# Reordering of engine streams at kernel start, in the MoBA query steps and around the attention pair steps, with an earlier hand-off of the first token block

A Trainium2 kernel in raw Bass, reviewed for correctness before it was run.

## The reference

~~~python
import math
import jax, jax.numpy as jnp
from jax import lax
import numpy as np
D_MODEL = 1024
BATCH = 1
SEQ = 256
DEPTH = 2
N_A_LAYERS = DEPTH // 2
N_B_LAYERS = DEPTH - N_A_LAYERS
HEAD_DIM = 64
DIFF_HEADS = D_MODEL // (2 * HEAD_DIM)
MOBA_HEADS = D_MODEL // HEAD_DIM
D_FF = 2816
ROPE_THETA = 10000.0
MOBA_BLOCK = 256
MOBA_TOPK = 3
DIFF_Q_CHUNK = 128
MOBA_Q_CHUNK = 64
FFN_RESIDUAL_SCALE = 0.5
NORM_EPS = 1e-6
kernel_name = "yoco_diffattn_moba_macaron_sandwich"
def rms_norm(x, g):
    xf = x.astype(jnp.float32)
    y = xf * lax.rsqrt(jnp.mean(xf * xf, axis=-1, keepdims=True) + NORM_EPS)
    return (y * g.astype(jnp.float32)).astype(x.dtype)
def rope_tables(seq, dim):
    pos = jnp.arange(seq, dtype=jnp.float32)
    inv_freq = 1.0 / (ROPE_THETA ** (jnp.arange(0, dim, 2, dtype=jnp.float32) / dim))
    ang = pos[:, None] * inv_freq[None, :]
    ang = jnp.concatenate([ang, ang], axis=-1)
    return jnp.cos(ang), jnp.sin(ang)
def apply_rope(x, cos, sin):
    c = cos[None, :, None, :].astype(x.dtype)
    s = sin[None, :, None, :].astype(x.dtype)
    x1, x2 = jnp.split(x, 2, axis=-1)
    rot = jnp.concatenate([-x2, x1], axis=-1)
    return x * c + rot * s
def macaron_half_ffn(x, g_pre, g_post, w_in, w_out):
    h = rms_norm(x, g_pre)
    gu = h @ w_in
    gate, up = jnp.split(gu, 2, axis=-1)
    y = (jax.nn.silu(gate) * up) @ w_out
    return x + FFN_RESIDUAL_SCALE * rms_norm(y, g_post)
def diff_attention(h, w_qkv, lam_vecs, subln, w_o, lam_init, cos, sin):
    B, S, _ = h.shape
    H, Dh = DIFF_HEADS, HEAD_DIM
    q, k, v = jnp.split(h @ w_qkv, 3, axis=-1)
    q = apply_rope(q.reshape(B, S, 2 * H, Dh), cos, sin).transpose(0, 2, 1, 3)
    k = apply_rope(k.reshape(B, S, 2 * H, Dh), cos, sin).transpose(0, 2, 1, 3)
    v = v.reshape(B, S, H, 2 * Dh).transpose(0, 2, 1, 3)
    lv = lam_vecs.astype(jnp.float32)
    lam = jnp.exp(jnp.sum(lv[0] * lv[1])) - jnp.exp(jnp.sum(lv[2] * lv[3])) + lam_init
    nq = S // DIFF_Q_CHUNK
    q_chunks = q.reshape(B, 2 * H, nq, DIFF_Q_CHUNK, Dh).transpose(2, 0, 1, 3, 4)
    kpos = jnp.arange(S)
    scale = Dh ** -0.5
    def one_chunk(args):
        c, qc = args
        qpos = c * DIFF_Q_CHUNK + jnp.arange(DIFF_Q_CHUNK)
        s = jnp.einsum('bhqd,bhkd->bhqk', qc, k).astype(jnp.float32) * scale
        s = jnp.where(kpos[None, :] <= qpos[:, None], s, -jnp.inf)
        p = jax.nn.softmax(s, axis=-1).reshape(B, H, 2, DIFF_Q_CHUNK, S)
        a = p[:, :, 0] - lam * p[:, :, 1]
        return jnp.einsum('bhqk,bhkd->bhqd', a.astype(v.dtype), v)
    o = lax.map(one_chunk, (jnp.arange(nq), q_chunks))
    o = o.transpose(1, 0, 3, 2, 4).reshape(B, S, H, 2 * Dh)
    o = rms_norm(o, subln) * (1.0 - lam_init)
    return o.reshape(B, S, D_MODEL) @ w_o
def shared_kv(x, kv_norm, kv_w, cos, sin):
    B, S, _ = x.shape
    H, Dh = MOBA_HEADS, HEAD_DIM
    k, v = jnp.split(rms_norm(x, kv_norm) @ kv_w, 2, axis=-1)
    k = apply_rope(k.reshape(B, S, H, Dh), cos, sin).transpose(0, 2, 1, 3)
    v = v.reshape(B, S, H, Dh).transpose(0, 2, 1, 3)
    nb = -(-S // MOBA_BLOCK)
    pad = nb * MOBA_BLOCK - S
    k = jnp.pad(k, ((0, 0), (0, 0), (0, pad), (0, 0)))
    v = jnp.pad(v, ((0, 0), (0, 0), (0, pad), (0, 0)))
    kb = k.reshape(B, H, nb, MOBA_BLOCK, Dh)
    vb = v.reshape(B, H, nb, MOBA_BLOCK, Dh)
    kmean = jnp.mean(kb.astype(jnp.float32), axis=3).astype(kb.dtype)
    return kb, vb, kmean
def moba_attention(h, w_q, w_o, kb, vb, kmean, cos, sin):
    B, S, _ = h.shape
    H, Dh = MOBA_HEADS, HEAD_DIM
    q = apply_rope((h @ w_q).reshape(B, S, H, Dh), cos, sin).transpose(0, 2, 1, 3)
    nb = kb.shape[2]
    topk = min(MOBA_TOPK, nb)
    nq = S // MOBA_Q_CHUNK
    q_chunks = q.reshape(B, H, nq, MOBA_Q_CHUNK, Dh).transpose(2, 0, 1, 3, 4)
    bi = jnp.arange(B)[:, None, None, None]
    hi = jnp.arange(H)[None, :, None, None]
    blk_ids = jnp.arange(nb)
    in_blk = jnp.arange(MOBA_BLOCK)
    scale = Dh ** -0.5
    def one_chunk(args):
        c, qc = args
        q0 = c * MOBA_Q_CHUNK
        qpos = q0 + jnp.arange(MOBA_Q_CHUNK)
        qblk = q0 // MOBA_BLOCK
        gate = jnp.einsum('bhqd,bhnd->bhqn', qc, kmean).astype(jnp.float32)
        gate = jnp.where(blk_ids < qblk, gate, -jnp.inf)
        _, idx = lax.top_k(gate, topk)
        valid = idx < qblk
        ksel = kb[bi, hi, idx]
        vsel = vb[bi, hi, idx]
        s_sel = jnp.einsum('bhqd,bhqjpd->bhqjp', qc, ksel).astype(jnp.float32) * scale
        s_sel = jnp.where(valid[..., None], s_sel, -jnp.inf)
        s_sel = s_sel.reshape(B, H, MOBA_Q_CHUNK, topk * MOBA_BLOCK)
        kown = lax.dynamic_index_in_dim(kb, qblk, axis=2, keepdims=False)
        vown = lax.dynamic_index_in_dim(vb, qblk, axis=2, keepdims=False)
        s_own = jnp.einsum('bhqd,bhpd->bhqp', qc, kown).astype(jnp.float32) * scale
        kpos = qblk * MOBA_BLOCK + in_blk
        s_own = jnp.where(kpos[None, :] <= qpos[:, None], s_own, -jnp.inf)
        p = jax.nn.softmax(jnp.concatenate([s_sel, s_own], axis=-1), axis=-1).astype(vb.dtype)
        p_sel = p[..., :topk * MOBA_BLOCK].reshape(B, H, MOBA_Q_CHUNK, topk, MOBA_BLOCK)
        p_own = p[..., topk * MOBA_BLOCK:]
        return (jnp.einsum('bhqjp,bhqjpd->bhqd', p_sel, vsel)
                + jnp.einsum('bhqp,bhpd->bhqd', p_own, vown))
    o = lax.map(one_chunk, (jnp.arange(nq), q_chunks))
    o = o.transpose(1, 0, 3, 2, 4).reshape(B, S, D_MODEL)
    return o @ w_o
def setup_inputs(seed: int = 0) -> dict:
    key = jax.random.key(seed)
    ks = jax.random.split(key, 16)
    f32 = jnp.float32
    nrm = lambda k, shape, s: jax.random.normal(k, shape, f32) * s
    gain = lambda k, shape: 1.0 + 0.05 * jax.random.normal(k, shape, f32)
    return {
        "x": jax.random.normal(ks[0], (BATCH, SEQ, D_MODEL), f32),
        "ffn_norm": gain(ks[1], (DEPTH, 2, 2, D_MODEL)),
        "ffn_w_in": nrm(ks[2], (DEPTH, 2, D_MODEL, 2 * D_FF), D_MODEL ** -0.5),
        "ffn_w_out": nrm(ks[3], (DEPTH, 2, D_FF, D_MODEL), D_FF ** -0.5),
        "mix_norm": gain(ks[4], (DEPTH, 2, D_MODEL)),
        "diff_w_qkv": nrm(ks[5], (N_A_LAYERS, D_MODEL, 3 * D_MODEL), D_MODEL ** -0.5),
        "diff_lambda": nrm(ks[6], (N_A_LAYERS, 4, HEAD_DIM), 0.1),
        "diff_subln": gain(ks[7], (N_A_LAYERS, 2 * HEAD_DIM)),
        "diff_w_o": nrm(ks[8], (N_A_LAYERS, D_MODEL, D_MODEL), D_MODEL ** -0.5),
        "kv_norm": gain(ks[9], (D_MODEL,)),
        "kv_w": nrm(ks[10], (D_MODEL, 2 * D_MODEL), D_MODEL ** -0.5),
        "moba_w_q": nrm(ks[11], (N_B_LAYERS, D_MODEL, D_MODEL), D_MODEL ** -0.5),
        "moba_w_o": nrm(ks[12], (N_B_LAYERS, D_MODEL, D_MODEL), D_MODEL ** -0.5),
    }
def reference(x, ffn_norm, ffn_w_in, ffn_w_out, mix_norm, diff_w_qkv, diff_lambda,
              diff_subln, diff_w_o, kv_norm, kv_w, moba_w_q, moba_w_o):
    S = x.shape[1]
    cos, sin = rope_tables(S, HEAD_DIM)
    kb = vb = kmean = None
    for l in range(DEPTH):
        if l == N_A_LAYERS:
            kb, vb, kmean = shared_kv(x, kv_norm, kv_w, cos, sin)
        x = macaron_half_ffn(x, ffn_norm[l, 0, 0], ffn_norm[l, 0, 1], ffn_w_in[l, 0], ffn_w_out[l, 0])
        h = rms_norm(x, mix_norm[l, 0])
        if l < N_A_LAYERS:
            lam_init = 0.8 - 0.6 * math.exp(-0.3 * l)
            y = diff_attention(h, diff_w_qkv[l], diff_lambda[l], diff_subln[l], diff_w_o[l],
                               lam_init, cos, sin)
        else:
            j = l - N_A_LAYERS
            y = moba_attention(h, moba_w_q[j], moba_w_o[j], kb, vb, kmean, cos, sin)
        x = x + rms_norm(y, mix_norm[l, 1])
        x = macaron_half_ffn(x, ffn_norm[l, 1, 0], ffn_norm[l, 1, 1], ffn_w_in[l, 1], ffn_w_out[l, 1])
    return x
_drawn_inputs = setup_inputs
def setup_inputs(seed=0):
    import zlib
    import numpy as np
    out = dict(_drawn_inputs(seed))
    spreads = {}
    factors = {}
    for name, (base, spread) in spreads.items():
        noise = np.random.default_rng([zlib.crc32(name.encode()), seed]).standard_normal(out[name].shape)
        drawn = base * np.exp(spread * noise) if base else spread * noise
        out[name] = __import__('jax').numpy.asarray(drawn.astype(out[name].dtype))
    for name, factor in factors.items():
        out[name] = (out[name] * factor).astype(out[name].dtype)
    return out
~~~

## The kernel before

This version passed the check below.

Parts that the change does not touch are left out, as marked.

~~~python
from contextlib import ExitStack
import concourse.bass as bass
from concourse import mybir
F32 = mybir.dt.float32
F32R = mybir.dt.float32r
BF16 = mybir.dt.bfloat16
ALU = mybir.AluOpType
ACT = mybir.ActivationFunctionType
P = 128
D = 1024
SEQ = 256
TB = SEQ // P
KT = D // P
HEAD = 64
HALF = HEAD // 2
PAIRS = D // (2 * HEAD)
D_FF = 2816
FC = 256
FSTEPS = D_FF // FC
COLS = 512
EPS = 1e-6
LAM_INIT = 0.2
FLT_MAX = 3.4028234663852886e38
SCALE = HEAD ** -0.5
ROOT_D = 32.0
assert ROOT_D ** 2 == D
FFN, DIFF, MOBA = "ffn", "diff", "moba"
PHASES = [(FFN, (0, 0), 0.5), (DIFF, 0, 1.0), (FFN, (0, 1), 0.5),
          (FFN, (1, 0), 0.5), (MOBA, 0, 1.0), (FFN, (1, 1), 0.5)]
NP = len(PHASES)
KV_PHASE = 3
COUNT = {FFN: FSTEPS, DIFF: PAIRS, MOBA: PAIRS + 2}
QUEUED = COUNT[MOBA] - PAIRS
STEPS = [COUNT[k] for k, _, _ in PHASES]
def before(per_phase):
    return [sum(per_phase(k) for k, _, _ in PHASES[:p]) for p in range(NP + 1)]
LAG = {FFN: 1, DIFF: 2, MOBA: 2 + QUEUED}
TURN0 = before(lambda k: 3 * COUNT[k] - LAG[k])
MID0 = before(lambda k: FSTEPS - 1 if k == FFN else PAIRS - 2)
GATE0 = before(lambda k: FSTEPS + 2 if k == FFN else 0)
PAIR0 = before(lambda k: 0 if k == FFN else PAIRS)
BLOCK0 = before(lambda k: 2 if k == FFN else 1)
def entry_width(kind, s):
    if kind == MOBA:
        return COLS if isinstance(s, int) and s < QUEUED else 2 * P
    return 2 * FC if kind == FFN else 3 * P
def fill_dmas(p, s, j):
    kind = PHASES[p][0]
    if (p, s) == (0, 0):
        return 2
    if j == 2:
        return 1
    return {FFN: 2, DIFF: 3, MOBA: 1 if s < QUEUED else 2}[kind]
DMAS = [fill_dmas(p, s, j) for p, (kind, _, _) in enumerate(PHASES) for s in range(STEPS[p])
        for j in range(3 if s >= LAG[kind] else 2)]
def turn_of(p, s, j):
    kind = PHASES[p][0]
    lag = LAG[kind]
# ... lines 59 to 66 left out
def build(nc, x, ffn_norm, ffn_w_in, ffn_w_out, mix_norm, diff_w_qkv, diff_lambda, diff_subln, diff_w_o,
          kv_norm, kv_w, moba_w_q, moba_w_o, rope_cos, rope_sin, out):
    with ExitStack() as ctx:
        def sb(name, shape, dt=F32):
            return ctx.enter_context(nc.sbuf_tensor(name, shape, dt))
        def psum(name, shape):
            return ctx.enter_context(nc.psum_tensor(name, shape, F32))
        def sem(name):
            return ctx.enter_context(nc.semaphore(name))
# ... lines 76 to 78 left out
        TAIL = 3
# ... lines 80 to 241 left out
        def _(sp):
# ... lines 243 to 254 left out
            def fill(p, s, j):
                turn, slot, _ = turn_of(p, s, j)
                if not isinstance(turn, int) or turn >= 3:
                    sp.wait_ge(lo_made, turn - 2)
                kind, w, _ = PHASES[p]
                for dst, src in (exit_dmas(kind, w, slot, s - LAG[kind]) if j == 2 else entry_dmas(kind, w, slot, j, s)):
                    sp.dma_start(dst, src).then_inc(w_loaded[slot], 16)
            def entry_dmas(kind, w, slot, half, s):
                k = slice(4 * half, 4 * half + 4)
# ... lines 264 to 276 left out
            def fill_first(half):
                for piece in range(2):
                    for dst, src in entry_dmas(FFN, PHASES[0][1], half, half, 0):
                        k = slice(2 * piece, 2 * piece + 2)
                        sp.dma_start(dst[:, k, :], src[:, k, :]).then_inc((first_loaded, w_loaded)[piece][half], 16)
            def exit_rows(kind, w):
                return ffn_w_out[w[0], w[1]] if kind == FFN else (diff_w_o if kind == DIFF else moba_w_o)[0]
# ... lines 284 to 327 left out
        def _(act):
            def split_hi(p, s, j):
                kind = PHASES[p][0]
                cols = exit_cols(kind) if j == 2 else 4 * entry_width(kind, s)
                turn, slot, landed = turn_of(p, s, j)
                act.wait_ge(w_loaded[slot], landed)
                if not isinstance(turn, int) or turn >= 3:
                    act.wait_ge(w_used, turn - 2)
                    act.wait_ge(lo_made, turn - 2)
                nc.scalar.activation(w_hi[:, slot, 0:cols], w_raw[:, slot, 0:cols], ACT.Copy).then_inc(hi_made, 1)
            def first_hi(half):
                for piece in range(2):
                    act.wait_ge((first_loaded, w_loaded)[piece][half], 32)
                    at = slice(piece * 2 * COLS, (piece + 1) * 2 * COLS)
                    nc.scalar.activation(w_hi[:, half, at], w_raw[:, half, at], ACT.Copy)\
                        .then_inc((first_hi_made, hi_made)[piece], 1)
            def tail_hi(p):
                act.wait_ge(tail_loaded, 16 * (p + 1))
                if p > 0:
                    act.wait_ge(y_done, 2 * p)
                nc.scalar.activation(w_hi[:, TAIL, :], w_raw[:, TAIL, :], ACT.Copy).then_inc(tail_hi_made, 1)
            def silu(p, s):
                act.wait_ge(w_used, turn_of(p, s, 1)[0] + 1)
                act.wait_ge(act_made, GATE0[p] + s + 1)
                for t in range(TB):
                    ins = nc.scalar.activation(silu_g[:, t, :], entry[:, t, 0:FC], ACT.Silu, scale=x_rs[:, t:t + 1])
                ins.then_inc(silu_made, 1)
            def silu_block(p, s, t):
                g = GATE0[p] + (0 if s == 0 else FSTEPS) + t
                if t == 0:
                    act.wait_ge(entry0_done, BLOCK0[p] + (1 if s == 0 else 2))
                else:
                    act.wait_ge(w_used, turn_of(p, s, 1)[0] + 1)
                if s == 0:
                    act.wait_ge(x_rs_made, 2 * p + t + 1)
                if g >= 2:
                    act.wait_ge(act_made, g if s > 0 else g - 1)
                nc.scalar.activation(silu_g[:, t, :], entry[:, t, 0:FC], ACT.Silu, scale=x_rs[:, t:t + 1])\
                    .then_inc(silu_made, 1)
            def middle_hi(m, cols, bank, used=None):
                act.wait_ge(m_turned, m + 1)
                if used is not None:
                    act.wait_ge(w_used, used)
                nc.scalar.activation(mT_hi[:, 0:cols // SEQ, :].rearrange("p k n -> p (k n)"), aux[:, bank, 0:cols],
                                     ACT.Copy).then_inc(mT_hi_made, 1)
            def tail_piece(buf, kind, i):
                return buf[:, :, i * P:(i + 1) * P] if kind == FFN else buf[:, i:i + 1, :]
            def tail_middle_hi(p, i):
                kind = PHASES[p][0]
                act.wait_ge(t_turned, 2 * p + i + 1)
                src = tail_bank(kind, i).rearrange("p (k n) -> p k n", k=2 if kind == FFN else 1)
                nc.scalar.activation(tail_piece(tT_hi, kind, i), src, ACT.Copy).then_inc(tT_hi_made, 1)
            def copy_q0(p, s, done):
                act.wait_ge(*done)
                act.wait_ge(x_rs_made, 2 * p + 1)
                nc.scalar.activation(q_all[:, 0, s * COLS:(s + 1) * COLS], entry[:, 0, :], ACT.Copy, scale=x_rs[:, 0:1])\
                    .then_inc(q0_copied, 1)
            def copy_qkv0(p, kind, c, done):
                q = PAIR0[p] + c
                act.wait_ge(*done)
# ... lines 388 to 402 left out
            def copy_qkT(q, banks=aux):
                act.wait_ge(qk_turned, q + 1)
                nc.scalar.activation(qkT[:].rearrange("p a n -> p (a n)"), banks[:, 0, :], ACT.Copy).then_inc(qkT_copied, 1)
            def square_o(q, kind, banks=aux):
                if kind == DIFF:
# ... lines 408 to 420 left out
            def copy_pT(q, kind, banks=aux):
                act.wait_ge(p_turned, q + 1)
                n = 1 if kind == DIFF else 2
                nc.scalar.activation(pT[:, 0:n, :], banks[:, 0:n, 0:3 * P], ACT.Copy).then_inc(pT_copied, 1)
            def square_y(p, t):
                act.wait_ge(y_done, 2 * p + t + 1)
# ... lines 427 to 444 left out
                    nc.scalar.activation(hT_hi[:, 4 * half:4 * half + 4, t * P:(t + 1) * P],
                                         turn_banks(t, half).rearrange("p (k n) -> p k n", k=4), ACT.Copy)\
                        .then_inc(hT_hi_made, 1)
            def kv_hi(i):
                t, half = i // 2, i % 2
                act.wait_ge(kv_turned, i + 1)
                nc.scalar.activation(kvT_hi[:, 4 * half:4 * half + 4, t * P:(t + 1) * P],
                                     aux[:, 1, :].rearrange("p (k n) -> p k n", k=4), ACT.Copy)\
                    .then_inc(kvT_hi_made, 1)
            first_hi(0)
            turned_hi(0, 0)
            first_hi(1)
            square_x(0, 0)
            turned_hi(0, 1)
            split_hi(0, 1, 0)
            square_x(0, 1)
            for p, (kind, w, _) in enumerate(PHASES):
                m0, q0, n, lead = MID0[p], PAIR0[p], STEPS[p], STEPS[p] - PAIRS
                if kind == FFN:
                    def exit_used(s):
                        return turn_of(p, s - 1, 2)[0] + 1
# ... lines 466 to 506 left out
                        turned_hi(p + 1, 1)
                        split_hi(p + 1, 1, 0)
                        square_x(p + 1, 1)
                else:
                    if kind == MOBA:
                        copy_q0(p, 0, (entry0_done, BLOCK0[p] + 1))
                        split_hi(p, 1, 1)
                        split_hi(p, 2, 0)
                        split_hi(p, 2, 1)
                        copy_q0(p, 1, (w_used, turn_of(p, 1, 1)[0] + 1))
                        split_hi(p, 3, 0)
                        copy_qkv0(p, kind, 0, (w_used, turn_of(p, lead, 1)[0] + 1))
                    else:
                        copy_qkv0(p, kind, 0, (entry0_done, BLOCK0[p] + 1))
                    split_hi(p, lead + 1, 1)
                    split_hi(p, lead + 2, 0)
                    if kind == DIFF:
                        act.wait_ge(lam_dot, 2)
                        nc.scalar.activation(lam_e[:], lam_e[:], ACT.Exp).then_inc(lam_exp, 1)
                    copy_qkT(q0)
                    exps(q0)
# ... lines 528 to 534 left out
                    exps(q0 + 1)
                    def pair_step(c, tail=False):
                        split_hi(p, lead + c, 0)
                        copy_qkv0(p, kind, c - 1, (w_used, turn_of(p, lead + c - 1, 1)[0] + 1))
# ... lines 539 to 544 left out
                        middle_hi(m0 + c - 2, SEQ, 1, turn_of(p, lead + c - 1, 2)[0] + 1)
                        copy_qkT(q0 + c - 1)
                        exps(q0 + c - 1)
                    with nc.scalar.Fori(3, PAIRS - 1) as c:
                        pair_step(c)
                    last = PAIRS - 1
                    pair_step(last, tail=True)
                    copy_qkv0(p, kind, last, (w_used, turn_of(p, n - 1, 1)[0] + 1))
                    copy_pT(q0 + last - 1, kind)
                    square_o(q0 + last - 1, kind)
                    split_hi(p + 1, 0, 0)
                    copy_qkT(q0 + last, entry)
                    split_hi(p + 1, 0, 1)
                    exps(q0 + last)
                    tail_middle_hi(p, 0)
                    copy_pT(q0 + last, kind, entry)
                    square_o(q0 + last, kind, entry)
                    tail_middle_hi(p, 1)
                    square_y(p, 0)
                    square_y(p, 1)
# ... lines 565 to 569 left out
        @block.vector
        def _(dve):
            def split_lo(p, s, j):
                kind = PHASES[p][0]
                cols = exit_cols(kind) if j == 2 else 4 * entry_width(kind, s)
                turn, slot, _ = turn_of(p, s, j)
                dve.wait_ge(hi_made, turn + 1)
                nc.vector.tensor_tensor(w_lo[:, slot, 0:cols], w_raw[:, slot, 0:cols],
                                        w_hi[:, slot, 0:cols].bitcast(F32), ALU.subtract).then_inc(lo_made, 1)
            def first_lo(half):
                for piece in range(2):
                    dve.wait_ge(*((first_hi_made, half + 1), (hi_made, half + 1))[piece])
                    at = slice(piece * 2 * COLS, (piece + 1) * 2 * COLS)
                    nc.vector.tensor_tensor(w_lo[:, half, at], w_raw[:, half, at], w_hi[:, half, at].bitcast(F32),
                                            ALU.subtract).then_inc((first_lo_made, lo_made)[piece], 1)
            def tail_lo(p):
                dve.wait_ge(tail_hi_made, p + 1)
                nc.vector.tensor_tensor(w_lo[:, TAIL, :], w_raw[:, TAIL, :], w_hi[:, TAIL, :].bitcast(F32), ALU.subtract)\
                    .then_inc(tail_lo_made, 1)
            def gate_rows(t):
                return nc.vector.scalar_tensor_tensor(out=act_row[:, t, :], in0=entry[:, t, FC:2 * FC], scalar=x_rs[:, t:t + 1],
                                                      in1=silu_g[:, t, :], op0=ALU.mult, op1=ALU.mult)
            def gate(g, m):
                dve.wait_ge(silu_made, g + 1)
                dve.wait_ge(m_turned, m)
                for t in range(TB):
                    ins = gate_rows(t)
                ins.then_inc(act_made, 1)
            def gate_block(p, s, t):
                dve.wait_ge(silu_made, GATE0[p] + (0 if s == 0 else FSTEPS) + t + 1)
                if s > 0:
                    dve.wait_ge(m_turned, MID0[p + 1])
                elif p > 0 and PHASES[p - 1][0] == FFN:
                    dve.wait_ge(t_turned, 2 * p)
# ... lines 604 to 606 left out
            def middle_lo(m, cols, bank):
                dve.wait_ge(mT_hi_made, m + 1)
                k = cols // SEQ
                nc.vector.tensor_tensor(mT_lo[:, 0:k, :].rearrange("p k n -> p (k n)"), aux[:, bank, 0:cols],
                                        mT_hi[:, 0:k, :].rearrange("p k n -> p (k n)").bitcast(F32), ALU.subtract)\
                    .then_inc(mT_lo_made, 1)
            def tail_piece(buf, kind, i):
                return buf[:, :, i * P:(i + 1) * P] if kind == FFN else buf[:, i:i + 1, :]
            def tail_middle_lo(p, i):
# ... lines 616 to 618 left out
                nc.vector.tensor_tensor(tail_piece(tT_lo, kind, i), src, tail_piece(tT_hi, kind, i).bitcast(F32),
                                        ALU.subtract).then_inc(tT_lo_made, 1)
            def copy_q1(p, s):
                dve.wait_ge(w_used, turn_of(p, s, 1)[0] + 1)
                dve.wait_ge(x_rs_made, 2 * p + 2)
                nc.vector.tensor_scalar(q_all[:, 1, s * COLS:(s + 1) * COLS], entry[:, 1, :], x_rs[:, 1:2], None, ALU.mult)\
                    .then_inc(q1_copied, 1)
            def copy_qkv1(p, kind, c):
                q = PAIR0[p] + c
                dve.wait_ge(w_used, turn_of(p, STEPS[p] - PAIRS + c, 1)[0] + 1)
                if positive(q):
                    dve.wait_ge(roped1, 2 * q)
                    dve.wait_ge(v_moved, q)
                if kind == MOBA:
                    if isinstance(c, int) and c == 0:
                        dve.wait_ge(kv_rs_made, 2)
                        dve.wait_ge(q1_copied, QUEUED)
                    nc.vector.tensor_copy(qkv_row[:, 1, 0:P], q_all[:, 1, bass.ds(c * P, P)])
                    nc.vector.tensor_scalar(qkv_row[:, 1, P:3 * P], entry[:, 1, 0:2 * P], kv_rs[:, 1:2], None, ALU.mult)\
# ... lines 638 to 701 left out
            def update_x(p, t, half):
# ... lines 703 to 705 left out
                nc.vector.scalar_tensor_tensor(out=x_res[:, t, at], in0=h_row[:, t, at], scalar=y_rs[:, t:t + 1],
                                               in1=x_res[:, t, at], op0=ALU.mult, op1=ALU.add).then_inc(x_updated, 1)
            def gain_x(b, t, half):
                if b > 0:
                    dve.wait_ge(x_updated, 4 * (b - 1) + 2 * t + half + 1)
# ... lines 711 to 714 left out
                nc.vector.tensor_tensor(h_row[:, t, at], x_res[:, t, at], g_pre[:, at], ALU.mult).then_inc(h_made, 1)
            def update_and_gain(p, t, between=()):
                for half in range(2):
                    update_x(p, t, half)
# ... lines 719 to 723 left out
            def turned_lo(b, t):
                for half in range(2):
                    dve.wait_ge(hT_hi_made, 4 * b + 2 * t + half + 1)
                    at = (slice(None), slice(4 * half, 4 * half + 4), slice(t * P, (t + 1) * P))
                    nc.vector.tensor_tensor(hT_lo[at], turn_banks(t, half).rearrange("p (k n) -> p k n", k=4),
                                            hT_hi[at].bitcast(F32), ALU.subtract).then_inc(hT_lo_made, 1)
            def kv_rows(t):
                dve.wait_ge(h_turned, 4 * KV_PHASE + 2 * t + 2)
                if t == 0:
                    dve.wait_ge(kv_gain_loaded, 16)
                nc.vector.tensor_tensor(h_row[:, t, :], x_res[:, t, :], g_kv[:], ALU.mult).then_inc(kvh_made, 1)
            def kv_lo(i):
                t, half = i // 2, i % 2
                dve.wait_ge(kvT_hi_made, i + 1)
                at = (slice(None), slice(4 * half, 4 * half + 4), slice(t * P, (t + 1) * P))
                nc.vector.tensor_tensor(kvT_lo[at], aux[:, 1, :].rearrange("p (k n) -> p k n", k=4),
                                        kvT_hi[at].bitcast(F32), ALU.subtract).then_inc(kvT_lo_made, 1)
            for t in range(TB):
                for half in range(2):
                    gain_x(0, t, half)
            first_lo(0)
            turned_lo(0, 0)
            first_lo(1)
            turned_lo(0, 1)
            split_lo(0, 1, 0)
            for p, (kind, w, _) in enumerate(PHASES):
                m0, g0, q0, n, lead = MID0[p], GATE0[p], PAIR0[p], STEPS[p], STEPS[p] - PAIRS
                more = p + 1 < NP
                if kind == FFN:
                    def ffn_step(s):
                        split_lo(p, s, 0)
                        gate(g0 + s, m0 + s - 1)
# ... lines 756 to 794 left out
                else:
                    if kind == DIFF:
                        dve.wait_ge(tables_loaded, 64)
                        for j in range(2):
                            at = 2 * j * HEAD
                            nc.vector.tensor_tensor_reduce(lam_pr[:, j * HEAD:(j + 1) * HEAD], lam_in[:, at:at + HEAD],
                                                           lam_in[:, at + HEAD:at + 2 * HEAD], 1.0, 0.0,
                                                           ALU.mult, ALU.add, lam_e[:, j:j + 1]).then_inc(lam_dot, 1)
                        nc.vector.tensor_scalar(g_sub[:], g_sub[:], (1.0 - LAM_INIT) * (2 * HEAD) ** 0.5, None, ALU.mult)\
                            .then_inc(lam_step, 1)
                    if kind == MOBA:
                        split_lo(p, 1, 1)
                        copy_q1(p, 0)
                        split_lo(p, 2, 0)
                        split_lo(p, 2, 1)
                        copy_q1(p, 1)
                        split_lo(p, 3, 0)
                    copy_qkv1(p, kind, 0)
                    rope1(q0)
                    split_lo(p, lead + 1, 1)
                    split_lo(p, lead + 2, 0)
                    if kind == DIFF:
                        dve.wait_ge(lam_exp, 1)
                        nc.vector.tensor_tensor(neg_lam[:], lam_e[:, 1:2], lam_e[:, 0:1], ALU.subtract).then_inc(lam_step, 1)
                        dve.wait_ge(lam_step, 2)
                        nc.vector.tensor_scalar(neg_lam[:], neg_lam[:], -LAM_INIT, None, ALU.add).then_inc(lam_made, 1)
                        dve.wait_ge(lam_made, 1)
                    masked_max(q0)
# ... lines 823 to 831 left out
                    def pair_step(c, tail=False):
                        copy_qkv1(p, kind, c - 1)
                        split_lo(p, lead + c, 0)
                        rope1(q0 + c - 1)
                        split_lo(p, lead + c, 1)
                        norm_o(q0 + c - 2, kind, (m_turned, m0 + c - 2))
                        middle_lo(m0 + c - 2, SEQ, 1)
                        if tail:
                            tail_lo(p)
                        masked_max(q0 + c - 1)
                        split_lo(p, lead + c, 2)
                        normalise(q0 + c - 1, kind)
                    with nc.vector.Fori(3, PAIRS - 1) as c:
                        pair_step(c)
                    last = PAIRS - 1
                    pair_step(last, tail=True)
                    copy_qkv1(p, kind, last)
                    rope1(q0 + last)
                    split_lo(p + 1, 0, 0)
                    masked_max(q0 + last, entry)
# ... lines 852 to 924 left out
        def _(pe):
            pe.wait_ge(consts_made, 2)
            def three_passes(out_ap, hi, lo, whi, wlo, start, stop):
                nc.tensor.matmul(out_ap, hi, whi, start=start, stop=False)
                nc.tensor.matmul(out_ap, hi, wlo, start=False, stop=False)
                return nc.tensor.matmul(out_ap, lo, whi, start=False, stop=stop)
            def entry_tile(kind, s, slot, k, t):
                kk, n = k % 4, entry_width(kind, s)
                at = slice(kk * n, (kk + 1) * n)
                tok = slice(t * P, (t + 1) * P)
                hi, lo = (kvT_hi, kvT_lo) if kind == MOBA and n != COLS else (hT_hi, hT_lo)
                return three_passes(entry[:, t, 0:n], hi[:, k, tok], lo[:, k, tok], w_hi[:, slot, at], w_lo[:, slot, at],
                                    k == 0, k == KT - 1)
            def exit_tile(slot, mh, ml, k, t, start, stop):
                tok = slice(t * P, (t + 1) * P)
                at = [slice(k * D + c * COLS, k * D + (c + 1) * COLS) for c in range(2)]
# ... lines 941 to 946 left out
            def turn_act(g, m):
                pe.wait_ge(act_made, g + 1)
                if positive(m):
                    pe.wait_ge(mT_lo_made, m)
                for k in range(2):
                    for t in range(TB):
                        tr = nc.tensor.transpose(aux[:, 0, k * SEQ + t * P:k * SEQ + (t + 1) * P],
                                                 act_row[:, t, k * P:(k + 1) * P], ident[:])
                tr.then_inc(m_turned, 1)
            def turn_act_block(p, t):
                pe.wait_ge(act_made, GATE0[p] + FSTEPS + t + 1)
                if t == 0:
                    pe.wait_ge(mT_lo_made, MID0[p + 1])
                for k in range(2):
                    tr = nc.tensor.transpose(aux[:, t, k * P:(k + 1) * P], act_row[:, t, k * P:(k + 1) * P], ident[:])
                tr.then_inc(t_turned, 1)
            def turn_qk(q, banks=aux):
                pe.wait_ge(roped0, 2 * q + 2)
                pe.wait_ge(roped1, 2 * q + 2)
# ... lines 966 to 971 left out
                tr.then_inc(qk_turned, 1)
            def turn_o(q, turned, banks=aux):
                pe.wait_ge(o_made, 2 * (q + 1))
                for t in range(TB):
                    tr = nc.tensor.transpose(banks[:, 1, t * P:(t + 1) * P], o_row[:, t, :], ident[:])
                tr.then_inc(turned, 1)
            def scores(q, freed=None, banks=aux):
                pe.wait_ge(qkT_copied, q + 1)
                if freed is not None:
                    pe.wait_ge(*freed)
                for sub in range(2):
                    rows = slice(sub * HEAD, (sub + 1) * HEAD)
                    for t in range(TB):
                        at = slice(0, P) if t == 0 else slice(P, 3 * P)
                        mm = nc.tensor.matmul(banks[:, sub, at], qkT[rows, 0, t * P:(t + 1) * P],
                                              qkT[rows, 1, 0:(t + 1) * P], start=True, stop=True)
                mm.then_inc(scores_made, 1)
            def turn_p(q, kind, banks=aux):
                if kind == DIFF:
                    pe.wait_ge(prob_made, 2 * (q + 1))
# ... lines 992 to 997 left out
            def prob_v(q, kind, banks=aux):
# ... lines 999 to 1001 left out
                for sub in range(1 if kind == DIFF else 2):
                    cols = slice(sub * HEAD, sub * HEAD + n)
                    for t in range(TB):
                        for kb in range(t + 1):
                            piece = t + kb
                            mm = nc.tensor.matmul(banks[:, 1, t * P + sub * HEAD:t * P + sub * HEAD + n],
                                                  pT[:, sub, piece * P:(piece + 1) * P], v_row[:, kb, cols],
                                                  start=(kb == 0), stop=(kb == t))
                mm.then_inc(pv_made, 1)
            def turn_rows(b, t):
                for half in range(2):
# ... lines 1013 to 1027 left out
                tr.then_inc(kv_turned, 1)
            turn_rows(0, 0)
            for p, (kind, w, _) in enumerate(PHASES):
                m0, g0, q0, n = MID0[p], GATE0[p], PAIR0[p], STEPS[p]
                more = p + 1 < NP
                def weights_split(s, j):
                    turn, slot, _ = turn_of(p, s, j)
                    pe.wait_ge(lo_made, turn + 1)
                    return slot
                def entry_step(s, between={}, bank1_free=None):
                    for k in range(KT):
                        if k % 4 == 0:
                            slot = weights_split(s, k // 4)
                        if k == 2 and bank1_free is not None:
                            bank1_free()
                            entry_tile(kind, s, slot, 0, 1)
                            entry_tile(kind, s, slot, 1, 1)
                        for stage in between.get(k, ()):
                            stage()
                        mm = entry_tile(kind, s, slot, k, 0)
                        if k >= 2 or bank1_free is None:
                            mm = entry_tile(kind, s, slot, k, 1)
                        if k % 4 == 3:
                            mm.then_inc(w_used, 1)
                for k in range(KT):
                    if k % 4 == 0:
                        pe.wait_ge(hT_lo_made, 4 * p + k // 4 + 1)
                        if p > 0:
                            weights_split(0, k // 4)
                        else:
                            pe.wait_ge(first_lo_made, k // 4 + 1)
                    elif k % 4 == 2 and p == 0:
                        pe.wait_ge(lo_made, k // 4 + 1)
                    if k == 6 and p > 0:
                        turn_rows(p, 1)
                    mm = entry_tile(kind, 0, turn_of(p, 0, k // 4)[1], k, 0)
                mm.then_inc(entry0_done, 1)
                if p == 0:
                    turn_rows(p, 1)
                for k in range(KT):
# ... lines 1068 to 1070 left out
                    if k % 4 == 3:
                        mm.then_inc(w_used, 1)
                        if p == KV_PHASE:
                            turn_kv(k // 4)
                if kind == FFN:
                    def exit_step(s, first=False):
                        slot = weights_split(s, 2)
                        pe.wait_ge(mT_lo_made, m0 + s)
                        for k in range(2):
                            for t in range(TB):
                                mm = exit_tile(slot, mT_hi, mT_lo, k, t, first and k == 0, False)
                        mm.then_inc(w_used, 1)
                    def ffn_step(s):
                        pe.wait_ge(act_made, g0 + s + 1)
# ... lines 1085 to 1090 left out
                    else:
                        stages = {3: [lambda: turn_act(g0 + 1, m0)]}
                    entry_step(1, stages, bank1_free=lambda: pe.wait_ge(act_made, g0 + 2))
                    exit_step(1, first=True)
                    turn_act(g0 + 2, m0 + 1)
# ... lines 1096 to 1099 left out
                    for k in range(KT):
                        if k % 4 == 0:
                            slot = weights_split(s, k // 4)
                        mm = entry_tile(kind, s, slot, k, 0)
                    mm.then_inc(entry0_done, 1)
                    out_slot = weights_split(s, 2)
                    pe.wait_ge(mT_lo_made, m0 + s)
                    for k in range(2):
                        exit_tile(out_slot, mT_hi, mT_lo, k, 0, False, False)
                    turn_act_block(p, 0)
                    for k in range(4):
                        mm = entry_tile(kind, s, turn_of(p, s, 0)[1], k, 1)
                    mm.then_inc(w_used, 1)
                    pe.wait_ge(tail_lo_made, p + 1)
                    pe.wait_ge(tT_lo_made, 2 * p + 1)
                    for k in range(2):
                        mm = exit_tile(TAIL, tT_hi, tT_lo, k, 0, False, k == 1)
                    mm.then_inc(y_done, 1)
                    for k in range(4, KT):
                        mm = entry_tile(kind, s, turn_of(p, s, 1)[1], k, 1)
                    mm.then_inc(w_used, 1)
                    exit_tile(out_slot, mT_hi, mT_lo, 0, 1, False, False)
                    turn_act_block(p, 1)
                    exit_tile(out_slot, mT_hi, mT_lo, 1, 1, False, False).then_inc(w_used, 1)
                    pe.wait_ge(tT_lo_made, 2 * p + 2)
                    exit_tile(TAIL, tT_hi, tT_lo, 0, 1, False, False)
                    if more:
                        turn_rows(p + 1, 0)
                    exit_tile(TAIL, tT_hi, tT_lo, 1, 1, False, True).then_inc(y_done, 1)
                else:
                    lead = n - PAIRS
                    def entry_free(c):
                        pe.wait_ge(qkv0_copied, q0 + c)
                        pe.wait_ge(qkv1_copied, q0 + c)
                    if kind == MOBA:
                        pe.wait_ge(q0_copied, 1)
                        entry_step(1, bank1_free=lambda: pe.wait_ge(q1_copied, 1))
                        pe.wait_ge(q0_copied, 2)
                        entry_step(2, bank1_free=lambda: pe.wait_ge(q1_copied, 2))
                    pe.wait_ge(qkv0_copied, q0 + 1)
                    entry_step(lead + 1, {3: [lambda: turn_qk(q0)], 4: [lambda: scores(q0)]},
                               bank1_free=lambda: pe.wait_ge(qkv1_copied, q0 + 1))
                    turn_p(q0, kind)
                    entry_free(2)
                    entry_step(lead + 2, {1: [lambda: prob_v(q0, kind)], 3: [lambda: turn_qk(q0 + 1)],
                                          5: [lambda: turn_o(q0, m_turned)],
                                          7: [lambda: scores(q0 + 1, (mT_lo_made, m0 + 1))]})
                    slot = weights_split(lead + 2, 2)
                    exit_tile(slot, mT_hi, mT_lo, 0, 0, True, False)
                    exit_tile(slot, mT_hi, mT_lo, 0, 1, True, False).then_inc(w_used, 1)
                    turn_p(q0 + 1, kind)
                    prob_v(q0 + 1, kind)
                    def pair_entry(c):
                        entry_free(c)
                        entry_step(lead + c, {3: [lambda: turn_o(q0 + c - 2, m_turned), lambda: turn_qk(q0 + c - 1)],
                                              4: [lambda: scores(q0 + c - 1, (mT_lo_made, m0 + c - 1))]})
                    with nc.tensor.Fori(3, PAIRS - 1) as c:
                        pair_entry(c)
                        slot = weights_split(lead + c, 2)
                        exit_tile(slot, mT_hi, mT_lo, 0, 0, False, False)
                        turn_p(q0 + c - 1, kind)
                        exit_tile(slot, mT_hi, mT_lo, 0, 1, False, False).then_inc(w_used, 1)
                        prob_v(q0 + c - 1, kind)
                    last = PAIRS - 1
                    pair_entry(last)
                    turn_p(q0 + last - 1, kind)
                    prob_v(q0 + last - 1, kind)
                    entry_free(PAIRS)
                    turn_qk(q0 + last, entry)
                    scores(q0 + last, banks=entry)
                    slot = weights_split(n - 1, 2)
                    exit_tile(slot, mT_hi, mT_lo, 0, 0, False, False)
                    exit_tile(slot, mT_hi, mT_lo, 0, 1, False, False).then_inc(w_used, 1)
                    turn_o(q0 + last - 1, t_turned)
                    turn_p(q0 + last, kind, entry)
                    prob_v(q0 + last, kind, entry)
                    pe.wait_ge(tail_lo_made, p + 1)
                    pe.wait_ge(tT_lo_made, 2 * p + 1)
                    exit_tile(TAIL, tT_hi, tT_lo, 0, 0, False, False)
                    turn_o(q0 + last, t_turned, entry)
                    pe.wait_ge(tT_lo_made, 2 * p + 2)
                    exit_tile(TAIL, tT_hi, tT_lo, 1, 0, False, True).then_inc(y_done, 1)
                    exit_tile(TAIL, tT_hi, tT_lo, 0, 1, False, False)
                    exit_tile(TAIL, tT_hi, tT_lo, 1, 1, False, True).then_inc(y_done, 1)
                    turn_rows(p + 1, 0)
_INS = ["x", "ffn_norm", "ffn_w_in", "ffn_w_out", "mix_norm", "diff_w_qkv", "diff_lambda", "diff_subln", "diff_w_o",
        "kv_norm", "kv_w", "moba_w_q", "moba_w_o"]
def kernel(**inputs):
# ... lines 1188 to 1196 left out
    args = [nc.dram_tensor(n, a.shape, mybir.dt.from_np(a.dtype), kind="ExternalInput").ap() for n, a in arrays.items()]
    args.append(nc.dram_tensor("out_0", (1, SEQ, D), F32, kind="ExternalOutput").ap())
# ... lines 1199 to 1202 left out
~~~

## The change

The change shortens stalls between engines without altering the arithmetic. The first weight splits are issued piece by piece, and the second token block's gain now comes after them. The MoBA entry steps finish token block 0 two tiles ahead of block 1 and signal it through `entry0_done`, so ScalarE can evacuate that bank while TensorE completes the other. Transposes, scores, exit tiles and weight splits in the pair steps are shifted so that each engine has independent work while it would otherwise wait.

~~~diff
--- before.py
+++ after.py
@@ -38,9 +38,9 @@
 TURN0 = before(lambda k: 3 * COUNT[k] - LAG[k])
 MID0 = before(lambda k: FSTEPS - 1 if k == FFN else PAIRS - 2)
 GATE0 = before(lambda k: FSTEPS + 2 if k == FFN else 0)
 PAIR0 = before(lambda k: 0 if k == FFN else PAIRS)
-BLOCK0 = before(lambda k: 2 if k == FFN else 1)
+BLOCK0 = before(lambda k: {FFN: 2, DIFF: 1, MOBA: 3}[k])
 def entry_width(kind, s):
     if kind == MOBA:
         return COLS if isinstance(s, int) and s < QUEUED else 2 * P
     return 2 * FC if kind == FFN else 3 * P
@@ -334,14 +334,13 @@
                 if not isinstance(turn, int) or turn >= 3:
                     act.wait_ge(w_used, turn - 2)
                     act.wait_ge(lo_made, turn - 2)
                 nc.scalar.activation(w_hi[:, slot, 0:cols], w_raw[:, slot, 0:cols], ACT.Copy).then_inc(hi_made, 1)
-            def first_hi(half):
-                for piece in range(2):
-                    act.wait_ge((first_loaded, w_loaded)[piece][half], 32)
-                    at = slice(piece * 2 * COLS, (piece + 1) * 2 * COLS)
-                    nc.scalar.activation(w_hi[:, half, at], w_raw[:, half, at], ACT.Copy)\
-                        .then_inc((first_hi_made, hi_made)[piece], 1)
+            def first_hi(half, piece):
+                act.wait_ge((first_loaded, w_loaded)[piece][half], 32)
+                at = slice(piece * 2 * COLS, (piece + 1) * 2 * COLS)
+                nc.scalar.activation(w_hi[:, half, at], w_raw[:, half, at], ACT.Copy)\
+                    .then_inc((first_hi_made, hi_made)[piece], 1)
             def tail_hi(p):
                 act.wait_ge(tail_loaded, 16 * (p + 1))
                 if p > 0:
                     act.wait_ge(y_done, 2 * p)
@@ -450,11 +449,13 @@
                 act.wait_ge(kv_turned, i + 1)
                 nc.scalar.activation(kvT_hi[:, 4 * half:4 * half + 4, t * P:(t + 1) * P],
                                      aux[:, 1, :].rearrange("p (k n) -> p k n", k=4), ACT.Copy)\
                     .then_inc(kvT_hi_made, 1)
-            first_hi(0)
+            first_hi(0, 0)
             turned_hi(0, 0)
-            first_hi(1)
+            first_hi(0, 1)
+            first_hi(1, 0)
+            first_hi(1, 1)
             square_x(0, 0)
             turned_hi(0, 1)
             split_hi(0, 1, 0)
             square_x(0, 1)
@@ -512,11 +513,11 @@
                         copy_q0(p, 0, (entry0_done, BLOCK0[p] + 1))
                         split_hi(p, 1, 1)
                         split_hi(p, 2, 0)
                         split_hi(p, 2, 1)
-                        copy_q0(p, 1, (w_used, turn_of(p, 1, 1)[0] + 1))
+                        copy_q0(p, 1, (entry0_done, BLOCK0[p] + 2))
                         split_hi(p, 3, 0)
-                        copy_qkv0(p, kind, 0, (w_used, turn_of(p, lead, 1)[0] + 1))
+                        copy_qkv0(p, kind, 0, (entry0_done, BLOCK0[p] + 3))
                     else:
                         copy_qkv0(p, kind, 0, (entry0_done, BLOCK0[p] + 1))
                     split_hi(p, lead + 1, 1)
                     split_hi(p, lead + 2, 0)
@@ -550,10 +551,10 @@
                     last = PAIRS - 1
                     pair_step(last, tail=True)
                     copy_qkv0(p, kind, last, (w_used, turn_of(p, n - 1, 1)[0] + 1))
                     copy_pT(q0 + last - 1, kind)
+                    split_hi(p + 1, 0, 0)
                     square_o(q0 + last - 1, kind)
-                    split_hi(p + 1, 0, 0)
                     copy_qkT(q0 + last, entry)
                     split_hi(p + 1, 0, 1)
                     exps(q0 + last)
                     tail_middle_hi(p, 0)
@@ -575,14 +576,13 @@
                 turn, slot, _ = turn_of(p, s, j)
                 dve.wait_ge(hi_made, turn + 1)
                 nc.vector.tensor_tensor(w_lo[:, slot, 0:cols], w_raw[:, slot, 0:cols],
                                         w_hi[:, slot, 0:cols].bitcast(F32), ALU.subtract).then_inc(lo_made, 1)
-            def first_lo(half):
-                for piece in range(2):
-                    dve.wait_ge(*((first_hi_made, half + 1), (hi_made, half + 1))[piece])
-                    at = slice(piece * 2 * COLS, (piece + 1) * 2 * COLS)
-                    nc.vector.tensor_tensor(w_lo[:, half, at], w_raw[:, half, at], w_hi[:, half, at].bitcast(F32),
-                                            ALU.subtract).then_inc((first_lo_made, lo_made)[piece], 1)
+            def first_lo(half, piece):
+                dve.wait_ge((first_hi_made, hi_made)[piece], half + 1)
+                at = slice(piece * 2 * COLS, (piece + 1) * 2 * COLS)
+                nc.vector.tensor_tensor(w_lo[:, half, at], w_raw[:, half, at], w_hi[:, half, at].bitcast(F32),
+                                        ALU.subtract).then_inc((first_lo_made, lo_made)[piece], 1)
             def tail_lo(p):
                 dve.wait_ge(tail_hi_made, p + 1)
                 nc.vector.tensor_tensor(w_lo[:, TAIL, :], w_raw[:, TAIL, :], w_hi[:, TAIL, :].bitcast(F32), ALU.subtract)\
                     .then_inc(tail_lo_made, 1)
@@ -737,14 +737,17 @@
                 dve.wait_ge(kvT_hi_made, i + 1)
                 at = (slice(None), slice(4 * half, 4 * half + 4), slice(t * P, (t + 1) * P))
                 nc.vector.tensor_tensor(kvT_lo[at], aux[:, 1, :].rearrange("p (k n) -> p k n", k=4),
                                         kvT_hi[at].bitcast(F32), ALU.subtract).then_inc(kvT_lo_made, 1)
-            for t in range(TB):
-                for half in range(2):
-                    gain_x(0, t, half)
-            first_lo(0)
+            gain_x(0, 0, 0)
+            gain_x(0, 0, 1)
+            first_lo(0, 0)
             turned_lo(0, 0)
-            first_lo(1)
+            first_lo(0, 1)
+            first_lo(1, 0)
+            first_lo(1, 1)
+            gain_x(0, 1, 0)
+            gain_x(0, 1, 1)
             turned_lo(0, 1)
             split_lo(0, 1, 0)
             for p, (kind, w, _) in enumerate(PHASES):
                 m0, g0, q0, n, lead = MID0[p], GATE0[p], PAIR0[p], STEPS[p], STEPS[p] - PAIRS
@@ -802,10 +805,10 @@
                                                            ALU.mult, ALU.add, lam_e[:, j:j + 1]).then_inc(lam_dot, 1)
                         nc.vector.tensor_scalar(g_sub[:], g_sub[:], (1.0 - LAM_INIT) * (2 * HEAD) ** 0.5, None, ALU.mult)\
                             .then_inc(lam_step, 1)
                     if kind == MOBA:
+                        copy_q1(p, 0)
                         split_lo(p, 1, 1)
-                        copy_q1(p, 0)
                         split_lo(p, 2, 0)
                         split_lo(p, 2, 1)
                         copy_q1(p, 1)
                         split_lo(p, 3, 0)
@@ -837,10 +840,13 @@
                         norm_o(q0 + c - 2, kind, (m_turned, m0 + c - 2))
                         middle_lo(m0 + c - 2, SEQ, 1)
                         if tail:
                             tail_lo(p)
+                        else:
+                            split_lo(p, lead + c, 2)
                         masked_max(q0 + c - 1)
-                        split_lo(p, lead + c, 2)
+                        if tail:
+                            split_lo(p, lead + c, 2)
                         normalise(q0 + c - 1, kind)
                     with nc.vector.Fori(3, PAIRS - 1) as c:
                         pair_step(c)
                     last = PAIRS - 1
@@ -1033,9 +1039,9 @@
                 def weights_split(s, j):
                     turn, slot, _ = turn_of(p, s, j)
                     pe.wait_ge(lo_made, turn + 1)
                     return slot
-                def entry_step(s, between={}, bank1_free=None):
+                def entry_step(s, between={}, bank1_free=None, ahead=False):
                     for k in range(KT):
                         if k % 4 == 0:
                             slot = weights_split(s, k // 4)
                         if k == 2 and bank1_free is not None:
@@ -1044,12 +1050,17 @@
                             entry_tile(kind, s, slot, 1, 1)
                         for stage in between.get(k, ()):
                             stage()
                         mm = entry_tile(kind, s, slot, k, 0)
-                        if k >= 2 or bank1_free is None:
+                        if not (k < 2 and bank1_free is not None or k >= KT - 2 and ahead):
                             mm = entry_tile(kind, s, slot, k, 1)
-                        if k % 4 == 3:
+                        if k == 3:
                             mm.then_inc(w_used, 1)
+                    if ahead:
+                        mm.then_inc(entry0_done, 1)
+                        for k in range(KT - 2, KT):
+                            mm = entry_tile(kind, s, slot, k, 1)
+                    mm.then_inc(w_used, 1)
                 for k in range(KT):
                     if k % 4 == 0:
                         pe.wait_ge(hT_lo_made, 4 * p + k // 4 + 1)
                         if p > 0:
@@ -1132,28 +1143,29 @@
                         pe.wait_ge(qkv0_copied, q0 + c)
                         pe.wait_ge(qkv1_copied, q0 + c)
                     if kind == MOBA:
                         pe.wait_ge(q0_copied, 1)
-                        entry_step(1, bank1_free=lambda: pe.wait_ge(q1_copied, 1))
+                        entry_step(1, bank1_free=lambda: pe.wait_ge(q1_copied, 1), ahead=True)
                         pe.wait_ge(q0_copied, 2)
-                        entry_step(2, bank1_free=lambda: pe.wait_ge(q1_copied, 2))
+                        entry_step(2, bank1_free=lambda: pe.wait_ge(q1_copied, 2), ahead=True)
                     pe.wait_ge(qkv0_copied, q0 + 1)
-                    entry_step(lead + 1, {3: [lambda: turn_qk(q0)], 4: [lambda: scores(q0)]},
+                    at_scores = 5 if kind == MOBA else 4
+                    entry_step(lead + 1, {3: [lambda: turn_qk(q0)], at_scores: [lambda: scores(q0)]},
                                bank1_free=lambda: pe.wait_ge(qkv1_copied, q0 + 1))
                     turn_p(q0, kind)
                     entry_free(2)
                     entry_step(lead + 2, {1: [lambda: prob_v(q0, kind)], 3: [lambda: turn_qk(q0 + 1)],
-                                          5: [lambda: turn_o(q0, m_turned)],
-                                          7: [lambda: scores(q0 + 1, (mT_lo_made, m0 + 1))]})
+                                          4: [lambda: turn_o(q0, m_turned)],
+                                          6: [lambda: scores(q0 + 1, (mT_lo_made, m0 + 1))]})
                     slot = weights_split(lead + 2, 2)
                     exit_tile(slot, mT_hi, mT_lo, 0, 0, True, False)
+                    turn_p(q0 + 1, kind)
                     exit_tile(slot, mT_hi, mT_lo, 0, 1, True, False).then_inc(w_used, 1)
-                    turn_p(q0 + 1, kind)
                     prob_v(q0 + 1, kind)
                     def pair_entry(c):
                         entry_free(c)
                         entry_step(lead + c, {3: [lambda: turn_o(q0 + c - 2, m_turned), lambda: turn_qk(q0 + c - 1)],
-                                              4: [lambda: scores(q0 + c - 1, (mT_lo_made, m0 + c - 1))]})
+                                              at_scores: [lambda: scores(q0 + c - 1, (mT_lo_made, m0 + c - 1))]})
                     with nc.tensor.Fori(3, PAIRS - 1) as c:
                         pair_entry(c)
                         slot = weights_split(lead + c, 2)
                         exit_tile(slot, mT_hi, mT_lo, 0, 0, False, False)
@@ -1162,15 +1174,15 @@
                         prob_v(q0 + c - 1, kind)
                     last = PAIRS - 1
                     pair_entry(last)
                     turn_p(q0 + last - 1, kind)
+                    slot = weights_split(n - 1, 2)
+                    exit_tile(slot, mT_hi, mT_lo, 0, 0, False, False)
                     prob_v(q0 + last - 1, kind)
                     entry_free(PAIRS)
                     turn_qk(q0 + last, entry)
+                    exit_tile(slot, mT_hi, mT_lo, 0, 1, False, False).then_inc(w_used, 1)
                     scores(q0 + last, banks=entry)
-                    slot = weights_split(n - 1, 2)
-                    exit_tile(slot, mT_hi, mT_lo, 0, 0, False, False)
-                    exit_tile(slot, mT_hi, mT_lo, 0, 1, False, False).then_inc(w_used, 1)
                     turn_o(q0 + last - 1, t_turned)
                     turn_p(q0 + last, kind, entry)
                     prob_v(q0 + last, kind, entry)
                     pe.wait_ge(tail_lo_made, p + 1)
~~~

## The check

The check is the build for the chip, then a run in the instruction-level simulator with its race detector on. The run must end, and the outputs must be finite and agree with the reference within bounds. The ways it can end:

A. it passes
B. a data race: two accesses to the same memory (SBUF, PSUM or DRAM) that nothing orders, a PSUM bank conflict among them
C. a semaphore race: a wait that different increments can meet, or an increment or clear that is not ordered with a wait and can change what the wait sees
D. deadlock or hang: instructions wait on each other for ever, whether the build finds the cycle, the simulator stops, or the run times out
E. NaN or inf turns up in an output or on the way
F. wrong values: finite, but they differ from the reference by more than the check allows
G. a read of memory that was never written or still holds another tile's data, or an access out of bounds
H. the build refuses the kernel: no space, an operand or instruction that the hardware rules do not allow, or a check of the builder such as low-precision accumulation
I. the chip stops the program with an error

## The review, before the run

Lines left out of the listing are inferred from the visible order of each engine's stream.

**`entry0_done` counts.** TensorE is the only engine that increments it. FFN gives 2, DIFF 1 and MOBA now 3 (step 0 plus two `ahead=True` steps). `BLOCK0` is therefore 0, 2, 3, 5, 7, 10. In MOBA the waits are 8, 9 and 10, matching the three increments. Phase 5 `silu_block` waits for 11 and 12, and its increments bring the count to 11 and 12. Safe.

**`entry_step` with `ahead`.** Block 0 runs k=0..7. Block 1 runs k=0,1 after `bank1_free`, then 2..5, then 6,7 after the signal. No tile is lost or doubled, and `slot` still names the second half for k=6,7. `w_used` still gets two increments, at k==3 and after the last tile. Without `ahead`, the final `mm` is tile (7,1), as before.

**Entry banks.** `copy_q0(p, 1, …)` and the first `copy_qkv0` read `entry[:, 0]` while TensorE writes `entry[:, 1]`. Each is one 2 KiB bank, so there is no collision. Bank 0 is rewritten only after `pe.wait_ge(q0_copied, 2)` or `pe.wait_ge(qkv0_copied, q0 + 1)`. The dropped `w_used` waits carried nothing else: `split_hi` has its own `w_used` and `lo_made` waits. `entry0_done` at B+3 also follows TensorE's wait for `q0_copied` 2, so `q_all` is ordered for ScalarE.

**`copy_q1(p, 0)` before `split_lo(p, 1, 1)`.** With T as the phase's first turn, the copy needs `w_used` ≥ T+2. TensorE gives that at the end of step 0, which uses only turns T and T+1. Turn T+3 is first needed at k=4 of step 1. No cycle.

**Kernel start.** `first_lo_made`, `lo_made` and `hT_lo_made` each keep the order of their own increments. TensorE's block 0 tiles need only `gain_x(0, 0, *)`, the four weight pieces and `turned_lo(0, 0)`. `turn_rows(0, 1)` follows that entry, and by then `gain_x(0, 1, *)` is reachable. The turn 3 and 4 refills wait for `lo_made` 1 and 2, so `w_loaded` cannot be met early.

**Exit tile after `turn_p(q0 + 1, kind)`.** Let X be turn (lead+2, 2). Its `w_used` now waits on the probabilities of pair q0+1. ScalarE's `split_hi` of X needs only `w_used` ≥ X-2. `middle_hi` for the next pair needs X+1, but it comes in `pair_step(3)`, after `exps(q0 + 1)`. Of `w_used`, VectorE's `copy_qkv1` for pair 1 waits only for turn (lead+1, 1). No cycle.

**Last pair.** `weights_split(n - 1, 2)` now precedes `prob_v(q0 + last - 1, kind)`. VectorE's split follows `masked_max(q0 + last - 1)`, whose scores are issued in `pair_entry(last)`, and needs no `prob_v`. The exit increment now follows `turn_qk`, which needs only the copies and ropes. The next phase's first two splits wait for turns through (n-1, 0) and (n-1, 1), both already used.

**`split_hi(p + 1, 0, 0)` before `square_o`.** VectorE's matching split precedes the last `masked_max`, and the weight fill depends on `lo_made`. Nothing feeding the split should need `square_o`.

**`split_lo(…, 2)` before `masked_max` in the loop.** Every `split_hi` of the step precedes `middle_hi`, on which VectorE has already waited through `middle_lo`. The order of `lo_made` is unchanged on trips 3 to 6 and in the tail.

**Moved stages.** `turn_o` from 5 to 4, scores from 7 to 6 and MoBA scores from 4 to 5 cross no semaphore increment. `turn_o` uses aux bank 1 and `turn_qk` bank 0. Their `o_made`, `qkT_copied` and `mT_lo_made` waits remain.

**Numerics.** Each PSUM accumulation keeps its k order and its start and stop flags. Moved transposes touch other banks than the open exit groups. No shape or dtype changes.

**Least trusted place.** The exit tile and its `w_used` increment around the last pair, because parts of the ScalarE, VectorE and DMA streams there are hidden. The visible order leaves no cycle.

A 90%, B 3%, C 1%, D 4%, E 0.3%, F 1%, G 0.3%, H 0.3%, I 0.1%.

Forecast: A

## The result

The version passed the check.

## Which parts matter

Each of these was run through the same check:

- the change without its part at lines 579 to 807 (from `def first_lo(half):`) of the kernel before: passed the check

## Why

The full version passed, and so did the version without the three VectorE edits at lines 579 to 807. The rest is argued from the printed lines and was not run separately.

**`entry0_done`.** TensorE alone raises it among the printed lines. With `BLOCK0 = before(lambda k: {FFN: 2, DIFF: 1, MOBA: 3}[k])` the phase bases are 0, 2, 3, 5, 7, 10. The MoBA waits `BLOCK0[p] + 1`, `+ 2` and `+ 3` are 8, 9 and 10. Its three increments are the step 0 one and two from `ahead=True`. The last phase then waits for 11 and 12.

Had MoBA kept 1, the last base would be 8. The two waits would be 9 and 10, which MoBA's own steps already meet, so `silu_block` could read `entry` before it is written (not run).

**Early evacuation of block 0.** `mm.then_inc(entry0_done, 1)` sits on tile k=7 of block 0, the last write of that accumulation. TensorE then writes only block 1, k=6 and 7. The Trainium skill, page "PSUM — Partial Sum Buffer", says that different banks do not collide. A block row is 512 fp32 columns, one bank; that it starts on a bank boundary is assumed, since the allocation is among the lines left out. TensorE returns to block 0 only after `pe.wait_ge(q0_copied, 2)` or `pe.wait_ge(qkv0_copied, q0 + 1)`. Placing the increment one tile earlier would have let ScalarE read an unfinished sum (not run).

**`w_used` inside `entry_step`.** There are still two increments per step, one at `if k == 3:` and one after the last tile. The stages moved between k=4 and k=7 cross no increment. The moves from 4 to 5, 5 to 4 and 7 to 6 therefore cannot withhold a `w_used` count that was not already behind the same stage.

**Exit tiles in the last pair.** They have no printed `mT_lo_made` wait of their own. `pair_entry(last)` has already issued `scores(q0 + c - 1, (mT_lo_made, m0 + c - 1))`, whose wait covers the middle they read.

Let Z be the turn of `(n - 1, 2)`. VectorE runs that `split_lo` before `normalise(q0 + last - 1, kind)`, and in the DIFF phase `turn_p` waits for `prob_made`. If `normalise`, whose body is left out, raises `prob_made`, the split is done in that phase when TensorE reaches the moved `weights_split`.

The moved increment of Z blocks nothing visible. `split_hi(p + 1, 0, 0)` is turn Z+1 and needs `w_used` of Z-1. `split_hi(p + 1, 0, 1)` needs Z. Both counts come from the two increments of `pair_entry(last)`. The first, with the `lo_made` count of Z-1 that VectorE's split of `(n - 1, 0)` gives, also shows why the split may stand before `square_o`.

**Exit tile after `turn_p(q0 + 1, kind)`.** Both tiles read `mT_hi` and `mT_lo`. The next overwrite is `middle_hi` in trip c=3, which waits for `turn_of(p, lead + c - 1, 2)[0] + 1`. That count comes from the second of those tiles, so the middle cannot be replaced between them.

**Kernel start and `copy_q1`.** The left-out run decides these. With ScalarE in the new order and VectorE in the old, the check also passed. TensorE's block 0 tiles wait only for `first_lo_made`, `lo_made` and the first two `hT_lo_made`, and either order supplies them. `copy_q1(p, 0)` waits for the two `w_used` counts of step 0 and for `x_rs_made` at `2 * p + 2`; no printed line makes either depend on `split_lo(p, 1, 1)`.

The evidence does not settle the other edits one by one. The lines left out, among them the exit bank choice and the MoBA wait in `turn_p`, are taken on trust from the pass. No timing is shown.

## On a chip

The pass does not show that the reordering saves time on a chip; nothing shown measures it. The Trainium skill, page "PSUM — Partial Sum Buffer", says a kernel in which one group's first matmul clears another group's bits gets wrong numbers and no error, so a chip run should also be compared with the reference.

## The review in hindsight

The forecast was right. The deciding steps were the count of `entry0_done` over all phases and the check of which `w_used` value each split and copy needs. The second finds no cycle through the delayed increments in the printed lines.

Its "Nothing feeding the split should need `square_o`" rests on the count in its paragraph on the last pair: turn Z+1 needs `w_used` of Z-1, which `if k == 3:` in `pair_entry(last)` supplies.

The review was thinner in one place. It said nothing of what orders `mT_hi` and `mT_lo` before the moved exit tiles of the last pair. The wait inside `scores` of `pair_entry(last)` is that order.

The place it trusted least, the last pair, was sensible: several edits of TensorE and ScalarE meet there, and nothing was run with only that part left out.

## What to carry to other kernels

When a semaphore gains increments in one phase, recompute the base of every later phase and compare each wait with the count it will meet; an old base can let later waits pass early. When an instruction that carries an increment is moved later, list who waits for that count and check that nothing it now stands behind depends on them. When a bank is handed over early, put the increment on the last write to that bank and find the wait that guards its next write.
